# A change to a kernel

A Trainium2 kernel in raw Bass. Each change is traced through the code before it is run; then its result is given, and at the end why.

## The inputs

From the reference program:

~~~python
D_MODEL = 1024
BATCH = 1
SEQ = 512
DEPTH = 1
N_META = 16
BLOCK = 128
MLA_HEADS = 8
QK_NOPE = 64
QK_ROPE = 32
V_HEAD = 64
Q_LORA = 256
KV_LORA = 128
ROPE_THETA = 10000.0
MLA_WIDTH = MLA_HEADS * V_HEAD
CONV_CH = 512
CONV_K = 31
CONV_WIDTH = CONV_CH
MIX_WIDTH = MLA_WIDTH + CONV_WIDTH
IN_COLS = 2 * CONV_CH + Q_LORA + KV_LORA + QK_ROPE
N_KEYS = 128
N_EXPERTS = N_KEYS * N_KEYS
PEER_HEADS = 8
PEER_DK = 128
PEER_DK_HALF = PEER_DK // 2
PEER_TOPK = 16
PEER_CHUNK = 128
NORM_EPS = 1e-6
N_HEADS = 16
HEAD_DIM = 64
ATTN_WIDTH = N_HEADS * HEAD_DIM
KV_LATENT = 128
IDX_HEADS = 8
IDX_DIM = 64
TOPK_MAX = 256
Q_BLOCK = 128
RNN_WIDTH = 1024
RNN_BLOCKS = 16
RNN_BLOCK_DIM = RNN_WIDTH // RNN_BLOCKS
CONV_WIDTH_2 = 4
LRU_C = 8.0
SPLITS = (ATTN_WIDTH, KV_LATENT, IDX_HEADS * IDX_DIM, IDX_DIM, IDX_HEADS, ATTN_WIDTH, RNN_WIDTH, RNN_WIDTH, 2 * D_MODEL)
IN_WIDTH = sum(SPLITS)
_drawn_inputs = setup_inputs
def setup_inputs(seed=0):
    out = dict(first_inputs(seed))
    for name, value in second_inputs(seed + 1).items():
        if name != "x":
            out[name + "_2"] = value
    return out
def setup_inputs(seed=0):
    import zlib
    import numpy as np
    out = dict(_drawn_inputs(seed))
    spreads = {}
    factors = {'g_q': 3.404,
     'g_conv_ln': 2.803,
     'b_conv_ln': 3.157,
     'g_out_attn': 3.22,
     'g_out_conv': 3.092,
     'g_ffn_norm': 5.393,
     'norm_gain_2': 3.874,
     'b_merge_2': 28.15,
     'kv_norm_gain_2': 8.0,
     'idx_ln_gain_2': 5.772,
     'idx_ln_bias_2': 6.702,
     'conv_b_2': 7.345,
     'b_rg_a_2': 64.0,
     'b_rg_x_2': 64.0,
     'final_norm_gain_2': 31.141}
    for name, (base, spread) in spreads.items():
        noise = np.random.default_rng([zlib.crc32(name.encode()), seed]).standard_normal(out[name].shape)
        drawn = base * np.exp(spread * noise) if base else spread * noise
        out[name] = __import__('jax').numpy.asarray(drawn.astype(out[name].dtype))
    for name, factor in factors.items():
        out[name] = (out[name] * factor).astype(out[name].dtype)
    return out
~~~

## The kernel

This version passes the check below. Parts that the changes do not touch are left out, as marked.

~~~python
from contextlib import ExitStack
import numpy as np
import concourse.bass as bass
from concourse import mybir
F32 = mybir.dt.float32
F32R = mybir.dt.float32r
BF16 = mybir.dt.bfloat16
U32 = mybir.dt.uint32
ALU = mybir.AluOpType
ACT = mybir.ActivationFunctionType
AX = mybir.AxisListType
D = 1024
META = 16
S = 512
T = META + S
KT = D // 128
# ... lines 17 to 89 left out
    def tell(self, *events):
        self.count += self.step
        for event in events:
            self.counts[event] = self.count
        return self.sem, self.step
    def at(self, *event):
        event = event[0] if len(event) == 1 else event
        return self.sem, self.counts[event] if self.planned else 1
# ... lines 98 to 103 left out
def build_program(nc, hT, wstream, gains, consts, trig, w_uq, w_ukv, keys, w_uk, w_uv, w_rg, u_rows, v_rows, out):
# ... lines 105 to 109 left out
    def signal(name, step=1):
        s = Signal(ctx.enter_context(nc.semaphore(name)), step)
        signals.append(s)
        return s
    def sb(stack, name, shape, dt=F32):
        return stack.enter_context(nc.sbuf_tensor(name, shape, dt))
    banks = [ctx.enter_context(nc.psum_tensor(f"bank{i}", [128, 512], F32)) for i in range(4)]
# ... lines 117 to 124 left out
    below_XL = sb(ctx, "below_XL", [128, KT, T])
# ... lines 126 to 130 left out
    ident = cst[:, 0:128]
# ... lines 132 to 138 left out
    st = sb(ctx, "st", [128, 4, 8])
    st_gg = sb(ctx, "st_gg", [128, 8])
    tmp = [sb(ctx, f"tmp{i}", [128, T]) for i in range(3)]
    sq = [sb(ctx, f"sq{i}", [128, T]) for i in range(2)]
    tmps = tmp + sq
    diag = sb(ctx, "diag", [128, 5, 128])
    rb = sb(ctx, "rb", [128, T])
# ... lines 146 to 148 left out
    def g(name, i=0):
        c = GCOL[name] + i
        return gn[:, c:c + 1]
    A = ExitStack()
# ... lines 153 to 155 left out
    cq = sb(A, "cq", [128, 3, T])
# ... lines 157 to 168 left out
    co = sb(A, "co", [128, 4, 512])
    AH = ExitStack()
    CHI = sb(AH, "CHI", [128, 4, 512], F32R)
# ... lines 172 to 275 left out
    def gated_of(c):
        return tmp[2][:, 0:512] if c == 0 else qT[:, c - 1, :]
# ... lines 278 to 287 left out
    st_a = [signal(f"st_a{i}", 16) for i in range(3)]
    ld_g = [signal(f"ld_g{i}", 16) for i in range(3)]
    ld_a = [signal(f"ld_a{i}", 16) for i in range(5)]
    st_out = signal("st_out", 16)
    w_hi, w_lo, w_lo_dve = signal("w_hi"), signal("w_lo"), signal("w_lo_dve")
# ... lines 293 to 298 stand in the diff
    scaled = signal("scaled")
    pad_done, consts_made = signal("pad_done"), signal("consts_made")
    z_out, rope_step, latent_norm = signal("z_out"), signal("rope_step"), signal("latent_norm")
    gate_in, gate_sig, conv_in = signal("gate_in"), signal("gate_sig"), signal("conv_in")
# ... lines 303 to 307 left out
    conv_mean, conv_step, conv_silu = signal("conv_mean"), signal("conv_step"), signal("conv_silu")
# ... lines 309 to 318 left out
        signal(x) for x in ("picked", "row_gelu", "row_sum_out", "row_sum_mm"))
# ... lines 320 to 328 left out
        signal(x) for x in ("lat_recip", "lat_norm", "lat_turned", "lat_o", "lat_gated"))
# ... lines 330 to 349 left out
    def q_of(m):
        return sq[0][:, 0:512] if m == 0 else rb[:, 0:512] if m == 1 else qT[:, m, :]
# ... lines 352 to 360 left out
            return row % NEARLY, row - NEARLY if row >= NEARLY else None
        x = row - EARLY_PICKS
        return x % NFETCH, row - NEARLY if x < NEARLY else row - NFETCH if x >= NFETCH else None
    def active(n, i):
# ... lines 365 to 371 stand in the diff
        def take(bank, *freed):
            for s, event in bank_freed.get(bank, ()):
                pe.wait_ge(*s.at(event))
            bank_freed[bank] = freed
        ring = [0]
        def next_bank(name, *freed):
            b = ring[0] % 4
            ring[0] += 1
            take(b, *freed)
            bank_of[name] = banks[b]
            return banks[b]
# ... lines 383 to 403 left out
        def ones_sums(src, n, bank, col, first, name, rows=128, last=False):
# ... lines 405 to 409 left out
        def broadcast(name, n, bank):
            for j, (a, m) in enumerate(token_tiles(n)):
                pe.wait_ge(*spread.at(name, j))
                mm = pe.matmul(bank[:, a:a + m], ones[0:m, :], diag[0:m, j, 0:m], start=True, stop=True)
            mm.then_inc(*bcast.tell(name))
# ... lines 415 to 440 left out
        def third_product():
# ... lines 442 to 446 left out
            for k in range(KT):
                if k == 4:
                    for j, (a, m) in enumerate(token_tiles(T)):
                        o = wide[1][:, a:a + m] if j < 4 else rest_in
                        pe.wait_ge(*spread.at("in", j))
                        mm = pe.matmul(o, ones[0:m, :], diag[0:m, j, 0:m], start=True, stop=True, skip_group_check=True)
                    mm.then_inc(*bcast.tell("in"))
# ... lines 454 to 463 left out
        pe.wait_ge(*added.at("in", 6))
        ones_sums(acc0, T, wide[0], 0, True, ("in", "acc"))
        pe.wait_ge(*squared.at("in", 7))
# ... lines 467 to 469 left out
        pe.wait_ge(*squared.at("q", 0))
        pe.wait_ge(*mean.at("in", 1))
        ones_sums(acc0, T, wide[0], 0, True, ("q", "acc"))
        pe.wait_ge(*squared.at("q", 1))
        ones_sums(sq[1], T, wide[0], 0, False, "q", last=True)
        pe.wait_ge(*squared.at("kv", 0))
        ones_sums(sq[0], T, wide[1], 0, True, "kv", last=True)
        def project_q(hd, bank=banks[2], key=2):
# ... lines 478 to 482 left out
        def project_k(pair, half, bank=banks[2], key=2):
# ... lines 484 to 487 left out
        def scores(n):
# ... lines 489 to 491 left out
            take(f"wide{n % 2}", (softened, n))
# ... lines 493 to 504 left out
        def turn(n):
# ... lines 506 to 508 left out
            take(0, (turned_out, n))
            pe.transpose(wide[0][0:META, 640:768], P[:, 0:META], ident)
            for i in range(qt + 1):
                mm = pe.transpose(banks[0][:, i * 128:i * 128 + 128], P[:, META + i * 128:META + i * 128 + 128], ident)
            mm.then_inc(*turned.tell(n))
# ... lines 514 to 520 stand in the diff
            for v, pt, o in two:
                pe.matmul(o, v[0:META, 0, :], pt[0:META, 512:640], start=True, stop=False, skip_group_check=True)
            for i in range(qt):
                for v, pt, o in two:
                    pe.matmul(o, v[:, 1 + i, :], pt[:, i * 128:i * 128 + 128], start=False, stop=False,
# ... lines 526 to 541 left out
        for c in range(4):
# ... lines 543 to 549 left out
            if c == 3:
# ... lines 551 to 553 left out
                for _ in taps(1, next_bank(("conv", 1), (conv_out, 1))):
                    pass
            product(XH, XL, *halves_of(("b", c), (gate_in, ("u", c))))
            if c == 0:
                pe.wait_ge(*mean.at("kv", 1))
                take("wide0", (latent_norm, 2))
                broadcast("kv", T, wide[0])
            if c == 1:
                pe.wait_ge(*ld_uq.at("uq"))
                pe.wait_ge(*ld_ukv.at("ukv"))
                pe.wait_ge(*latent_norm.at(2))
# ... lines 565 to 567 left out
                for _ in taps(0, next_bank(("conv", 0), (conv_out, 0))):
                    pass
            if c == 2:
                project_k(0, 1, wide[1], "wide1")
                project_q(1, wide[0], "wide0")
        def last_taps():
            for c in (2, 3):
                take(1, (conv_out, c))
# ... lines 576 to 601 stand in the diff
            return (x_hi, ("oc", k)), ((x_lo_pool, x_lo_dve)[k % 2], ("oc", k))
        def attention_ready(k):
            return (x_hi, ("oa", k)), ((x_lo_pool, x_lo_dve)[k % 2], ("oa", k))
        def half_out(half, m):
            n = W_OUT + 4 * (1 - half) + m // 2
            b = (CONV_BANKS if half else ATTENTION_BANKS)[m]
            take(b, (h_added, ("out", half, m)))
            bank_of["out", half, m] = bank = banks[b]
            for k in range(4):
# ... lines 611 to 618 left out
                x1 = CHI[:, k, :] if half else XH[:, k, 0:512]
# ... lines 620 to 629 left out
        conv_mms, half_mms = last_taps(), conv_half()
        for n in range(len(UNITS) + 4):
            if 1 < n < len(UNITS):
                scores(n)
            if 0 < n < 5:
                next(conv_mms, None)
                next(conv_mms, None)
# ... lines 637 to 647 left out
                if n >= step and (n - step) % 8 == 0 and n - step < 32:
                    values(*(n - step + u for u in units))
            if 0 < n < 5:
                next(conv_mms, None)
                next(conv_mms, None)
# ... lines 653 to 666 stand in the diff
        for _ in half_mms:
            pass
        for m in range(8):
            for _ in half_out(0, m):
                pass
        ring[0] += 1 + -ring[0] % 4
        tile[0] = W_Q
        def raw_ready(k):
            return (x_hi, ("raw", k)), (x_lo_dve, ("raw", k))
        for m in range(8):
            product(GH, GL, *full(("qp", m), (qp_made, m)), x_ready=raw_ready if m == 0 else None)
            if m == 0:
                pe.wait_ge(*softened.at(30))
                pe.wait_ge(*turned_out.at(31))
                pe.wait_ge(*added.at("ffn", 6))
                ones_sums(tmp[0], 512, wide[0], 0, True, ("ffn", "acc"))
                pe.wait_ge(*squared.at("ffn", 7))
                ones_sums(sq[0], 512, wide[0], 0, False, "ffn", last=True)
            if m == 1:
                pe.wait_ge(*scaled.at("oa", 3))
                broadcast("ffn", 512, wide[1])
            for k in ((), (), (0,), (1,), (2,), (3,), (4,), (5, 6, 7))[m]:
                pe.wait_ge(*scaled.at("ffn", k))
                pe.transpose(wide[0][:, k * 128:k * 128 + 128], tmps[k % 5][:, 0:FETCH],
                             ident).then_inc(*xtok_mm.tell(k))
        def ffn_ready(k):
            return (x_hi, ("ffn", k)), (x_lo_dve if k % 3 == 1 else x_lo_pool, ("ffn", k))
        def route(tt):
            q0 = tt * 128
            for half in range(2):
                if tt == 0 and half == 0:
                    pe.wait_ge(*rb_ready.at("ffn"))
# ... lines 699 to 802 left out
        for pair in range(4):
# ... lines 804 to 1016 left out
    def scalar(act):
# ... lines 1018 to 1025 left out
        def stream():
            if tile[0] == 0:
                split_hi(1)
            split_hi(tile[0] + 2)
            tile[0] += 1
# ... lines 1031 to 1034 left out
        def square(dst, src, name, k, scale=1.0):
            act.activation(dst, src, ACT.Square, scale=scale).then_inc(*squared.tell((name, k)))
        def to_rb(name, n, bank):
            act.wait_ge(*bcast.at(name))
            act.copy(rb[:, 0:n], bank[:, 0:n]).then_inc(*rb_ready.tell(name))
        def identity(layer, dst=ident_psum):
# ... lines 1041 to 1046 left out
        def square_in(k):
            if k > 2:
                act.wait_ge(*added.at("in", k - 2))
# ... lines 1050 to 1064 left out
        act.wait_ge(*bcast.at("in"))
        act.copy(rb[:, 512:T], rest_in)
        act.copy(rb[:, 0:512], wide[1][:, 0:512]).then_inc(*rb_ready.tell("in"))
        tile[0] = 2
        act.copy(identb[:, :], ident).then_inc(*consts_made.tell("identb"))
        act.copy(cmaskb[:, :], cmask).then_inc(*consts_made.tell("cmaskb"))
# ... lines 1071 to 1078 left out
        act.wait_ge(*added.at("in", 6))
# ... lines 1080 to 1085 left out
        def conv_evict(c):
            act.wait_ge(*tap_mm.at(c))
            act.activation(co[:, c, :], bank_of["conv", c][:, :], ACT.Identity,
                           bias=g("conv_b", c)).then_inc(*conv_out.tell(c))
# ... lines 1090 to 1094 left out
        def project_k(pair, half, bank):
# ... lines 1096 to 1100 left out
            act.copy(kTh[2 * pair % 4 + 1][0:64, a:b], bank[64:128, 0:b - a]).then_inc(*qk_act.tell(("k", pair, half)))
# ... lines 1102 to 1108 left out
        def turn(n):
# ... lines 1110 to 1114 left out
            act.copy(PTb[n % 4][:, 0:cols], banks[0][:, 0:cols]).then_inc(*turned_out.tell(n))
        for c in range(4):
# ... lines 1117 to 1124 left out
            for j, (a, b) in enumerate(CH):
                u = tmp[(2 * c + 1) % 3]
# ... lines 1127 to 1133 left out
                soften(1)
            if c == 1:
                for i in range(5):
                    m = META if i == 0 else 128
                    act.wait_ge(*v_mm.at(i))
# ... lines 1139 to 1173 stand in the diff
                conv_evict(n // 2 + 1)
            if 0 <= n - 3 < len(UNITS):
                turn(n - 3)
            if n < len(UNITS):
                hd, qt = UNITS[n]
                if n > 1:
                    soften(n)
                pair, step = n // 8 + 1, n % 8
                if pair < 4 and step in (0, 2):
                    project_q(2 * pair + step // 2, banks[2])
                elif pair < 4 and step in (4, 5):
                    project_k(pair, step - 4, banks[2])
# ... lines 1186 to 1195 stand in the diff
        roots("oa", 512)
        stream()
        for c in range(4):
            act.wait_ge(*scaled.at("oa", c))
            act.copy(XH[:, c, 0:512], below_XL[:, c, 0:512]).then_inc(*x_hi.tell(("oa", c)))
        for m in range(8):
            if m % 2 == 0:
                stream()
            if m > 0:
                act.wait_ge(*h_added.at("out", 0, m - 1))
                scaled_hi(GH[:, m - 1, :], hx[m - 1], g("g_ffn", m - 1), "raw", m - 1)
                if m > 3:
                    act.wait_ge(*added.at("ffn", m - 3))
                square((tmp[0] if m == 1 else sq[m % 2])[:, 0:512], hx[m - 1], "ffn", m - 1)
        act.wait_ge(*h_added.at("out", 0, 7))
        scaled_hi(GH[:, 7, :], hx[7], g("g_ffn", 7), "raw", 7)
        act.wait_ge(*added.at("ffn", 5))
        square(sq[0][:, 0:512], hx[7], "ffn", 7)
# ... lines 1214 to 1216 left out
        to_rb("ffn", 512, wide[1])
        for k in range(KT):
            act.wait_ge(*scaled.at("ffn", k))
            act.copy(XH[:, k, FETCH:S], tmps[k % 5][:, FETCH:S]).then_inc(*x_hi.tell(("ffn", k)))
# ... lines 1221 to 1224 left out
        act.copy(xtok, wide[0][:, :].rearrange("p (k d) -> p k d", k=KT)).then_inc(*xtok_out.tell("sbuf"))
        act.copy(iota_psum, iota).then_inc(*iota_out.tell("psum"))
# ... lines 1227 to 1275 left out
        act.copy(wide[0][:, :].rearrange("p (k d) -> p k d", k=KT), xtok).then_inc(*xtok_out.tell("psum"))
        act.wait_ge(*scat_mm.at(REST // 4 - 1))
        def final_squares(m):
            act.wait_ge(*h_added.at("V", N_GROUPS - 1, m))
            if m == 0:
                act.wait_ge(*h_added.at("rows"))
                act.wait_ge(*scaled.at("gg"))
            scaled_hi(FH[:, m, :], hx[m], gg[:, m:m + 1], "fresh", m)
            for name, i, scale in (("fin", 0, 1.0), ("fin2", 1, g("g_fin", m))):
                if m > 1:
                    act.wait_ge(*added.at(name, m - 1))
# ... lines 1287 to 1382 left out
        for c in range(8):
# ... lines 1384 to 1395 left out
            act.activation(b2[:, 0:512], bank_of[c, "r"][:, :], ACT.Sigmoid,
                           bias=g("b_a", c)).then_inc(*branch_sig.tell((c, "r")))
            act.wait_ge(*branch_mm.at(c, "i"))
            act.activation(b3[:, 0:512], bank_of[c, "i"][:, :], ACT.Sigmoid,
                           bias=g("b_x", c)).then_inc(*branch_sig.tell((c, "i")))
            if c < 7:
# ... lines 1402 to 1404 left out
                act.activation(mixed[:, c, :], bank_of["mg", c][:, :], ACT.Sigmoid,
                               bias=g("b_merge", 8 + c)).then_inc(*merge_made.tell(c))
# ... lines 1407 to 1410 left out
            act.activation(b3[:, 0:512], b2[:, 0:512], ACT.Tanh,
                           scale=sps[:, 7, c:c + 1]).then_inc(*branch_act.tell((c, "tanh")))
            act.activation(b2[:, 0:512], b2[:, 0:512], ACT.Exp,
                           scale=sps[:, 6, c:c + 1]).then_inc(*branch_act.tell((c, "exp")))
# ... lines 1415 to 1424 left out
        for m in range(7, 8):
            act.wait_ge(*gemm.at("mg", m))
            act.activation(mixed[:, m, :], bank_of["mg", m][:, :], ACT.Sigmoid,
                           bias=g("b_merge", 8 + m)).then_inc(*merge_made.tell(m))
# ... lines 1429 to 1445 left out
        for m in range(EARLY_MERGES):
            stream()
            act.wait_ge(*gemm.at("ma", m))
            act.activation(ma[:, m, :], bank_of["ma", m][:, :], ACT.Sigmoid,
                           bias=g("b_merge", m)).then_inc(*late_out.tell(("ma", m)))
# ... lines 1451 to 1456 left out
        def merge_in(m):
            act.wait_ge(*gemm.at("ma", m))
            act.activation(ma[:, m, :], bank_of["ma", m][:, :], ACT.Identity,
                           bias=g("b_merge", m)).then_inc(*late_out.tell(("ma", m)))
        def gated_hi(c):
            act.wait_ge(*lat_gated.at(c))
            act.copy(XH[:, c, 0:512], gated_of(c)).then_inc(*x_hi.tell(("og", c)))
        latent_q(0)
        for n in range(len(UNITS2) + 7):
# ... lines 1466 to 1486 left out
            if 0 <= n - 4 < len(UNITS2) and UNITS2[n - 4][1] == 3:
# ... lines 1488 to 1491 left out
                act.copy(tmp[hd % 2][:, 0:512], (halves[3], banks[2])[hd % 2][:, :]).then_inc(*lat_o.tell(hd))
# ... lines 1493 to 1495 left out
        def mixed_hi(m):
            act.wait_ge(*mixed_step.at("mix", m))
            act.copy(mixed_high[:, m, :], mixed[:, m, :]).then_inc(*x_hi.tell(("mix", m)))
# ... lines 1499 to 1505 left out
        for m in range(8):
            stream()
            if 0 < m < 6:
                act.wait_ge(*h_added.at("out2", m - 1))
                if m > 3:
                    act.wait_ge(*added.at("end", m - 3))
                square((tmp[0] if m == 1 else sq[m % 2])[:, 0:512], hx[m - 1], "end", m - 1)
        warm_sqrt()
        for x in range(2):
            a, b = 256 * x, 256 * x + 256
            for m in range(5, 8):
                act.wait_ge(*h_added.at("out2", m, x))
                if (m, x) == (7, 0):
                    act.wait_ge(*added.at("end", 3))
                square((tmp[1], tmp[2], sq[0])[m - 5][:, a:b], hx[m][:, a:b], "end", (m, x))
                if (m, x) == (5, 1):
                    act.wait_ge(*mean.at("end", 0))
                    act.sqrt(st[:, 1, 0:2], st[:, 0, 0:2]).then_inc(*root.tell(("end", 0)))
        act.wait_ge(*mean.at("end", 1))
        act.sqrt(st[:, 1, 2:4], st[:, 0, 2:4]).then_inc(*root.tell(("end", 1)))
    def vector(dve):
        def statistic(name, n, bank, col, size, slot, after=None):
            for part, (p, a, b) in enumerate(parts_of(n)):
                if part == 0:
                    dve.wait_ge(*sums.at(name))
                    if after:
                        dve.wait_ge(*spread.at(*after))
                dve.tensor_scalar(st[0:p, 0, a:b], bank[0:p, col + a:col + b], 1.0 / size, EPS, ALU.mult,
                                  ALU.add).then_inc(*mean.tell((name, part)))
                dve.wait_ge(*root.at(name, part))
                dve.reciprocal(st[0:p, slot, a:b], st[0:p, 1, a:b]).then_inc(*inverse.tell((name, part)))
        def mean_of(name, bank, size, after):
            dve.wait_ge(*sums.at(name))
            dve.wait_ge(*spread.at(*after))
            dve.tensor_scalar(st[:, 0, 0:4], bank[:, 0:4], 1.0 / size, EPS, ALU.mult, ALU.add).then_inc(
                *mean.tell((name, 0)))
        def inverse_of(name, slot):
            dve.wait_ge(*root.at(name, 0))
            dve.reciprocal(st[:, slot, 0:4], st[:, 1, 0:4]).then_inc(*inverse.tell((name, 0)))
        def scaled_lo(lo, src, gain, hi, k, name):
# ... lines 1546 to 1560 stand in the diff
        def minus_high(lo, src, hi):
            return dve.tensor_tensor(lo, src, hi.bitcast(F32), ALU.subtract)
        def split_lo(n):
            if on_vector(n):
                dve.wait_ge(*w_hi.at(n))
                minus_high(wl[n % NSPLIT][:, :], wraw[n % NRAW][:, :], wh[n % NSPLIT][:, :]).then_inc(*w_lo_dve.tell(n))
        dve.wait_ge(*ld_gn.at("gn"))
        for k in range(KT):
# ... lines 1569 to 1571 left out
            elif k > 2:
                add_square(acc0, sq[(k - 3) % 2][:, :], "in", k - 2)
        add_square(acc0, sq[1][:, :], "in", 6)
# ... lines 1575 to 1577 left out
        diagonals("in", T, 2, ones_at=ident_first)
        def evict(i):
            for j, (a, b) in enumerate(CH):
                dve.wait_ge(*gemm.at("in", i, j))
                if i == 0:
                    dve.wait_ge(*rb_ready.at("in"))
# ... lines 1584 to 1589 left out
        for j, (a, b) in enumerate(CH):
# ... lines 1591 to 1601 left out
            dve.tensor_tensor(kr[96:128, a:b], kr[64:96, a:b], u[64:96, a:b],
                              ALU.add).then_inc(*rope_step.tell(("twin", j)))
            dve.tensor_tensor(kr[64:96, a:b], kr[64:96, a:b], u[64:96, a:b],
                              ALU.add).then_inc(*rope_step.tell(("kr", j)))
# ... lines 1606 to 1631 left out
        for c in range(4):
            v, u = tmp[(2 * c) % 3], tmp[(2 * c + 1) % 3]
            if c == 0:
                diagonals("q", T, 2, after="in")
                dve.wait_ge(*bcast.at("q"))
                for i in range(2):
                    dve.scalar_tensor_tensor(cqn[:, i, :], cq[:, i, :], g("g_q", i), wide[1][:, 0:T], ALU.mult,
                                             ALU.mult).then_inc(*latent_norm.tell(i))
            for j, (a, b) in enumerate(CH):
                dve.wait_ge(*gemm.at("a", c, j))
                if c > 0:
                    dve.wait_ge(*conv_in.at(c - 1, 1))
# ... lines 1644 to 1648 left out
            if c == 0:
                diagonals("kv", T, 3, after="q")
                dve.wait_ge(*bcast.at("kv"))
                dve.scalar_tensor_tensor(cqn[:, 2, :], cq[:, 2, :], g("g_kv"), wide[0][:, 0:T], ALU.mult,
                                         ALU.mult).then_inc(*latent_norm.tell(2))
            for j, (a, b) in enumerate(CH):
                dve.wait_ge(*gemm.at("b", c, j))
                dve.tensor_tensor(u[:, a:b], bank_of["b", c, j][:, 0:b - a], rb[:, a:b],
# ... lines 1657 to 1659 left out
                dve.tensor_tensor(hc[:, c, PADC + a:PADC + b], v[:, a:b], u[:, a:b],
                                  ALU.mult).then_inc(*conv_in.tell((c, j)))
            if c == 2:
                project_q(1, wide[0])
                copy_kr(1)
            if c == 3:
# ... lines 1666 to 1702 stand in the diff
        def attention_lo(c):
            dve.wait_ge(*x_hi.at("oa", c))
            minus_high(XL[:, c, 0:512], below_XL[:, c, 0:512], XH[:, c, 0:512]).then_inc(*x_lo_dve.tell(("oa", c)))
        def add_half(half, m):
            dve.wait_ge(*gemm.at("out", half, m))
            dve.tensor_tensor(hx[m], bank_of["out", half, m][:, :], hx[m], ALU.add).then_inc(
                *h_added.tell(("out", half, m)))
        for n in range(len(UNITS) + 4):
            if n < len(UNITS):
# ... lines 1712 to 1715 left out
                if pair < 4 and step in (0, 2):
                    if n == 0:
                        dve.wait_ge(*gemm.at("tile", W_OUT - 1))
                    project_q(2 * pair + step // 2, banks[2])
                elif pair == 1 and step in (4, 5):
                    copy_kr(step - 2)
            if 0 < n <= len(UNITS):
                normalize(n - 1)
# ... lines 1724 to 1731 stand in the diff
        diagonals("oa", 512, 2, after="oc")
        add_half(1, 5)
        dve.wait_ge(*bcast.at("oa"))
        for c in range(4):
            dve.scalar_tensor_tensor(below_XL[:, c, 0:512], below_XL[:, c, 0:512], g("g_oa", c), wide[1][:, 0:512],
                                     ALU.mult, ALU.mult).then_inc(*scaled.tell(("oa", c)))
        attention_lo(1)
        attention_lo(3)
        add_half(1, 6)
        add_half(1, 7)
        for m in range(8):
            dve.wait_ge(*h_added.at("out", 1, m))
            add_half(0, m)
            if m > 0:
                scaled_lo(GL[:, m - 1, :], hx[m - 1], g("g_ffn", m - 1), GH[:, m - 1, :], m - 1, "raw")
            if m > 2:
                add_square(tmp[0][:, 0:512], sq[(m - 1) % 2][:, 0:512], "ffn", m - 2)
        scaled_lo(GL[:, 7, :], hx[7], g("g_ffn", 7), GH[:, 7, :], 7, "raw")
        add_square(tmp[0][:, 0:512], sq[1][:, 0:512], "ffn", 6)
        statistic("ffn", 512, wide[0], 0, D, 2, after=("oa", 3))
        diagonals("ffn", 512, 2, after="oa")
        dve.wait_ge(*rb_ready.at("ffn"))
        for k in range(KT):
            if k > 4:
                dve.wait_ge(*xtok_mm.at(k - 5))
                dve.wait_ge(*x_hi.at("ffn", k - 5))
                if (k - 5) % 3 != 1:
                    dve.wait_ge(*x_lo_pool.at("ffn", k - 5))
            dve.scalar_tensor_tensor(tmps[k % 5][:, 0:512], hx[k], g("g_ffn", k), rb[:, 0:512], ALU.mult,
                                     ALU.mult).then_inc(*scaled.tell(("ffn", k)))
            dve.wait_ge(*gemm.at("qp", k))
            dve.tensor_tensor(qp[:, k, :], bank_of["qp", k][:, :], rb[:, 0:512], ALU.mult).then_inc(*qp_made.tell(k))
            if k % 3 == 1:
                dve.wait_ge(*x_hi.at("ffn", k))
                minus_high(XL[:, k, FETCH:S], tmps[k % 5][:, FETCH:S],
                           XH[:, k, FETCH:S]).then_inc(*x_lo_dve.tell(("ffn", k)))
        dve.tensor_scalar(code[:, 0, :], iota[:, 0:16], 1.0, 128.0, ALU.add, ALU.mult).then_inc(*routed.tell("code 0"))
        dve.tensor_scalar(code[:, 1, :], iota[:, 0:16], 128.0, None, ALU.mult).then_inc(*routed.tell("code"))
        def route(tt):
            for half in range(2):
# ... lines 1772 to 1775 left out
                for src, u in units:
                    dve.max(sv[:, u, 0:8], src).then_inc(*routed.tell((tt, "first", u)))
                yield
                for src, u in units:
                    dve.wait_ge(*routed.at(tt, "first", u))
                    dve.max_index(siu[:, u, 0:8], sv[:, u, 0:8], src).then_inc(*routed.tell((tt, "first at", u)))
# ... lines 1782 to 1803 left out
            dve.tensor_tensor(cand[:, :, 0:16], s4[:, :, 0, 0:1].to_broadcast([128, 8, 16]), s4[:, :, 1, :],
                              ALU.add).then_inc(*routed.tell((tt, "row 0")))
            dve.tensor_tensor(cand[:, :, 16:72].rearrange("p h (a b) -> p h a b", a=7),
                              s4[:, :, 0, 1:8].unsqueeze(3).to_broadcast([128, 8, 7, 8]),
                              s4[:, :, 1, 0:8].unsqueeze(2).to_broadcast([128, 8, 7, 8]),
                              ALU.add).then_inc(*routed.tell((tt, "rows 1 to 7")))
            dve.tensor_tensor(cand[:, :, 72:80], s4[:, :, 0, 8:16], s4[:, :, 1, 0:1].to_broadcast([128, 8, 8]),
                              ALU.add).then_inc(*routed.tell((tt, "pairs")))
# ... lines 1812 to 2161 left out
        for n in range(len(UNITS2) + 7):
# ... lines 2163 to 2181 left out
            if 0 <= n - 6 < len(UNITS2) and UNITS2[n - 6][1] == 3 and UNITS2[n - 6][0] % 2:
# ... lines 2183 to 2188 left out
                dve.tensor_tensor(gated_of(c), banks[2][:, :], ga[:, c, :], ALU.mult).then_inc(*lat_gated.tell(c))
        dve.wait_ge(*x_hi.at("og", 7))
        minus_high(XL[:, 7, 0:512], gated_of(7), XH[:, 7, 0:512]).then_inc(*x_lo_dve.tell(("og", 7)))
        def mixed_lo(m):
            dve.wait_ge(*x_hi.at("mix", m))
            minus_high(mixed_low[:, m, :], mixed[:, m, :], mixed_high[:, m, :]).then_inc(*x_lo_dve.tell(("mix", m)))
        for m in range(8):
# ... lines 2196 to 2202 left out
            dve.tensor_tensor(mixed[:, m, :], u, mixed[:, m, :], ALU.add).then_inc(*mixed_step.tell(("mix", m)))
# ... lines 2204 to 2206 left out
        for m in range(5):
            dve.wait_ge(*gemm.at("out2", m))
            dve.tensor_tensor(hx[m], bank_of["out2", m][:, :], hx[m], ALU.add).then_inc(*h_added.tell(("out2", m)))
# ... lines 2210 to 2212 left out
        def last_tokens(m, x):
            a, b = 256 * x, 256 * x + 256
            dve.wait_ge(*gemm.at("out2", m, x))
            dve.tensor_tensor(hx[m][:, a:b], bank_of["out2", m, x][:, 0:256], hx[m][:, a:b],
                              ALU.add).then_inc(*h_added.tell(("out2", m, x)))
        def end_statistic(x):
            c = 2 * x
            if x == 0:
                dve.wait_ge(*ident_out.at("end"))
                dve.wait_ge(*bcast.at("fin"))
            dve.wait_ge(*sums.at("end", x))
            dve.tensor_scalar(st[:, 0, c:c + 2], wide[0][:, c:c + 2], 1.0 / D, EPS, ALU.mult,
                              ALU.add).then_inc(*mean.tell(("end", x)))
            dve.wait_ge(*root.at("end", x))
            dve.reciprocal(st[:, 2, c:c + 2], st[:, 1, c:c + 2]).then_inc(*inverse.tell(("end", x)))
            dve.wait_ge(*inverse.at("end", x))
            for j in range(c, c + 2):
                dve.tensor_scalar(diag[:, j, :], ident_psum, st[:, 2, j:j + 1], None,
                                  ALU.mult).then_inc(*spread.tell(("end", j)))
        def out_tokens(x, *ks):
            a, b = 256 * x, 256 * x + 256
            dve.wait_ge(*bcast.at("end", x))
# ... lines 2235 to 2248 left out
    def gpsimd(pool):
# ... lines 2250 to 2260 left out
        def stream(tiles=1):
            for _ in range(tiles):
                if tile[0] == 0:
                    split_lo(1)
                split_lo(tile[0] + 2)
                tile[0] += 1
        pool.memset(hc[:, :, 0:PADC], 0.0).then_inc(*pad_done.tell("before"))
        pool.memset(hc[:, :, PADC + T:HCOLS], 0.0).then_inc(*pad_done.tell("hc"))
        def tap_weights(c):
            w = gn[:, GCOL["conv_w"] + 32 * c:GCOL["conv_w"] + 32 * c + 32]
            pool.tensor_tensor(tapw[c].rearrange("p (b j) -> p b j", b=32), folded.unsqueeze(1).to_broadcast([128, 32, 32]),
                               w.unsqueeze(2).to_broadcast([128, 32, 32]), ALU.mult).then_inc(*tap_w.tell(c))
        pool.wait_ge(*ld_gn.at("gn"))
        pool.wait_ge(*ld_cst.at("cst"))
        tap_weights(0)
        tap_weights(1)
        stream(11)
# ... lines 2278 to 2288 stand in the diff
        stream(5)
        def splits_of(name, tiles, a=0):
            for k in range(KT):
                if k in tiles:
                    stream()
                if k % 3 != 1:
                    pool.wait_ge(*x_hi.at(name, k))
# ... lines 2296 to 2299 left out
        def route(tt):
            for _ in range(25):
# ... lines 2302 to 2356 left out
        for c in range(7):
            pool.wait_ge(*x_hi.at("og", c))
# ... lines 2359 to 2369 left out
        def stream(tiles=1):
            for _ in range(tiles):
                if tile[0] == 0:
                    load_w(4)
                load_w(tile[0] + 5)
                tile[0] += 1
# ... lines 2376 to 2583 left out
~~~

## The check

Each version is built for the chip and then run in the instruction-level simulator with its race detector on. The run must end, and the outputs must be finite and agree with the reference within bounds. A version can fail by a data race, a semaphore race, a deadlock, NaN or inf, wrong values, a read of memory that it has not written, or a refusal by the build. The simulator fills memory that was never written with NaN and refuses most reads of bytes that still belong to an earlier tile.

## Change 1, to the kernel above

~~~diff
--- before.py
+++ after.py
@@ -293,6 +293,8 @@
     gemm = signal("gemm")
     x_hi, x_lo_dve, x_lo_pool = signal("x_hi"), signal("x_lo_dve"), signal("x_lo_pool")
     squared, added = signal("squared"), signal("added")
+    squared_pool, raw_kept = signal("squared_pool"), signal("raw_kept")
+    biased, gated_conv = signal("biased"), signal("gated_conv")
     sums, mean, root, inverse = signal("sums"), signal("mean"), signal("root"), signal("inverse")
     spread, bcast, rb_ready = signal("spread"), signal("bcast"), signal("rb_ready")
     ident_out = signal("ident_out")
@@ -365,7 +367,7 @@
         return (bank_of["U", 0, i] if n == 0 else tmps[U_AT[n, i] % 5])[:, 0:REST]
     CONV_BANKS, ATTENTION_BANKS = (1, 2, 1, 2, 1, 2, 0, 3), (1, 2, 0, 3, 1, 2, 0, 3)
     def half_steps(n):
-        return 0 if n < 23 else 2 - n % 2
+        return 0 if n < 28 else 2
     def tensor(pe):
         tile = [0]
         bank_freed = {}
@@ -514,7 +516,7 @@
         def values(*units):
             hd, qt = UNITS[units[0]]
             if qt == 0:
-                take(3, (squared, ("oa", hd // 2)))
+                take(3, (raw_kept, hd // 2))
             pe.wait_ge(*turned_out.at(units[1]))
             two = [(vt[:, :, (hd + p) * 64:(hd + p) * 64 + 64], PTb[n % 4],
                     banks[3][64 * p:64 * p + 64, qt * 128:qt * 128 + 128]) for p, n in enumerate(units)]
@@ -576,26 +578,26 @@
                 yield from taps(c, banks[1])
         def conv_norms(n):
             if n == 6:
-                take(1, (rb_ready, "ln"))
+                take(1, (conv_step, ("centred", 3)))
                 for c in range(4):
                     mm = pe.matmul(banks[1][:, :], inv512[:, :], co[:, c, :], start=c == 0, stop=c == 3)
                 mm.then_inc(*conv_mean.tell("mean"))
-            if n == 10:
-                pe.wait_ge(*conv_step.at("centred", 3))
+            if n == 12:
+                take(1, (conv_step, ("ln", 3)))
                 pe.wait_ge(*added.at("ln", 2))
                 ones_sums(cq[:, 1, :], 512, banks[1], 0, True, ("ln", "acc"))
-                pe.wait_ge(*squared.at("ln", 3))
+                pe.wait_ge(*squared_pool.at("ln", 3))
                 ones_sums(sq[0], 512, banks[1], 0, False, "ln", last=True)
-            if n == 12:
+            if n == 14:
                 pe.wait_ge(*mean.at("ln", 0))
                 broadcast("ln", 512, banks[1])
-            if n == 17:
+            if n == 22:
                 take(1, (scaled, ("oc", 3)))
                 pe.wait_ge(*added.at("oc", 2))
                 ones_sums(cq[:, 1, :], 512, banks[1], 0, True, ("oc", "acc"))
-                pe.wait_ge(*squared.at("oc", 3))
+                pe.wait_ge(*squared_pool.at("oc", 3))
                 ones_sums(tmp[0], 512, banks[1], 0, False, "oc", last=True)
-            if n == 19:
+            if n == 24:
                 pe.wait_ge(*mean.at("oc", 0))
                 broadcast("oc", 512, banks[1])
         def conv_ready(k):
@@ -653,14 +655,12 @@
             conv_norms(n)
             for _ in range(half_steps(n)):
                 next(half_mms, None)
-        for _ in range(2):
-            next(half_mms, None)
         pe.wait_ge(*softened.at(31))
         pe.wait_ge(*added.at("oa", 2))
         ones_sums(cq[:, 0, :], 512, wide[1], 0, True, ("oa", "acc"))
-        pe.wait_ge(*squared.at("oa", 3))
+        pe.wait_ge(*squared_pool.at("oa", 3))
         ones_sums(cq[:, 2, :], 512, wide[1], 0, False, "oa", last=True)
-        for _ in range(6):
+        for _ in range(8):
             next(half_mms, None)
         pe.wait_ge(*mean.at("oa", 0))
         broadcast("oa", 512, wide[1])
@@ -1139,35 +1139,20 @@
                     act.copy(vt[0:m, i, :], bank_of["v", i][0:m, :]).then_inc(*v_made.tell(i))
                 conv_evict(0)
         def conv_norms(n):
-            if n == 7:
-                act.wait_ge(*latent_norm.at(2))
-            if n in (7, 8):
-                for c in ((0, 1), (2, 3))[n - 7]:
-                    act.wait_ge(*conv_step.at("centred", c))
-                    if c == 3:
-                        act.wait_ge(*added.at("ln", 1))
-                    square((sq[(c - 1) % 2] if c else cq[:, 1, :])[:, 0:512], co[:, c, :], "ln", c)
-            if n == 10:
+            if n == 12:
                 roots("ln", 512)
-            if n == 12:
+            if n == 15:
                 act.wait_ge(*gate_in.at(("u", 3, 1)))
-                to_rb("ln", 512, banks[1])
-            if n == 14:
-                for c in range(4):
-                    act.wait_ge(*conv_step.at("ln", c))
-                    act.activation(co[:, c, :], co[:, c, :], ACT.Silu, bias=g("b_ln", c)).then_inc(*conv_silu.tell(c))
-            if n in (14, 15):
-                for c in ((0, 1), (2, 3))[n - 14]:
-                    act.wait_ge(*conv_silu.at(c))
-                    if c == 3:
-                        act.wait_ge(*conv_in.at(3, 1))
-                    square((cq[:, 1, :], sq[0], sq[1], tmp[0])[c][:, 0:512], co[:, c, :], "oc", c)
-            if n == 17:
+            if 15 <= n < 19:
+                c = n - 15
+                act.wait_ge(*biased.at(c))
+                act.activation((sq, tmp)[c // 2][c % 2][:, 0:512], co[:, c, :], ACT.Tanh,
+                               scale=0.5).then_inc(*conv_silu.tell(c))
+            if n == 22:
                 roots("oc", 512)
-            if n in (20, 21):
-                for c in ((0, 1), (2, 3))[n - 20]:
-                    act.wait_ge(*scaled.at("oc", c))
-                    act.copy(CHI[:, c, :], co[:, c, :]).then_inc(*x_hi.tell(("oc", c)))
+            if 24 <= n < 28:
+                act.wait_ge(*scaled.at("oc", n - 24))
+                act.copy(CHI[:, n - 24, :], co[:, n - 24, :]).then_inc(*x_hi.tell(("oc", n - 24)))
         act.wait_ge(*gemm.at("tile", W_OUT - 1))
         for n in range(len(UNITS) + 4):
             if n in (3, 5):
@@ -1186,10 +1171,7 @@
             if n - 4 in (7, 15, 23, 31):
                 pair = (n - 4) // 8
                 act.wait_ge(*valued.at(n - 4))
-                act.copy(below_XL[:, pair, 0:512], banks[3][:, :])
-                if pair > 1:
-                    act.wait_ge(*added.at("oa", pair - 1))
-                square(cq[:, 0 if pair == 0 else 2, 0:512], banks[3][:, :], "oa", pair)
+                act.copy(below_XL[:, pair, 0:512], banks[3][:, :]).then_inc(*raw_kept.tell(pair))
             conv_norms(n)
             if n in (6, 9, 29, 34):
                 stream()
@@ -1546,15 +1528,19 @@
             dve.wait_ge(*x_hi.at(name, k))
             dve.scalar_tensor_tensor(lo, src, gain, hi.bitcast(F32), ALU.mult,
                                      ALU.subtract).then_inc(*x_lo_dve.tell((name, k)))
-        def diagonals(name, n, slot, after=None, ones_at=ident):
+        def diagonals(name, n, slot, after=None, ones_at=ident, factor=None):
             if after:
                 dve.wait_ge(*bcast.at(after))
             dve.wait_ge(*inverse.at(name, len(parts_of(n)) - 1))
             for j, (a, m) in enumerate(token_tiles(n)):
-                dve.tensor_scalar(diag[0:m, j, 0:m], ones_at[0:m, 0:m], st[0:m, slot, j:j + 1], None,
-                                  ALU.mult).then_inc(*spread.tell((name, j)))
+                if factor is None:
+                    dve.tensor_scalar(diag[0:m, j, 0:m], ones_at[0:m, 0:m], st[0:m, slot, j:j + 1], None,
+                                      ALU.mult).then_inc(*spread.tell((name, j)))
+                else:
+                    dve.tensor_scalar(diag[0:m, j, 0:m], ones_at[0:m, 0:m], st[0:m, slot, j:j + 1], factor,
+                                      ALU.mult, ALU.mult).then_inc(*spread.tell((name, j)))
         def add_square(acc, q, name, k):
-            dve.wait_ge(*squared.at(name, k))
+            dve.wait_ge(*(squared_pool if name in ("ln", "oc", "oa") else squared).at(name, k))
             if k > 1:
                 dve.wait_ge(*added.at(name, k - 1))
             dve.tensor_tensor(acc, acc, q, ALU.add).then_inc(*added.tell((name, k)))
@@ -1666,37 +1652,41 @@
                 soften(0)
                 soften(1)
         def conv_norms(n):
-            if n in (6, 7):
+            if 6 <= n < 10:
                 dve.wait_ge(*conv_mean.at("mean"))
-                for c in ((0, 1), (2, 3))[n - 6]:
-                    dve.tensor_tensor(co[:, c, :], co[:, c, :], banks[1][:, :],
-                                      ALU.subtract).then_inc(*conv_step.tell(("centred", c)))
-            if n in (8, 9):
-                add_square(cq[:, 1, 0:512], sq[n - 8][:, 0:512], "ln", n - 7)
-            if n == 10:
+                dve.tensor_tensor(co[:, n - 6, :], co[:, n - 6, :], banks[1][:, :],
+                                  ALU.subtract).then_inc(*conv_step.tell(("centred", n - 6)))
+            if n in (10, 11):
+                add_square(cq[:, 1, 0:512], sq[n - 10][:, 0:512], "ln", n - 9)
+            if n == 12:
                 mean_of("ln", banks[1], 512, ("q", 4))
-            if n == 11:
+            if n == 13:
                 inverse_of("ln", 2)
                 diagonals("ln", 512, 2, after="kv")
-            if n in (12, 13):
-                dve.wait_ge(*rb_ready.at("ln"))
-                for c in ((0, 1), (2, 3))[n - 12]:
-                    dve.scalar_tensor_tensor(co[:, c, :], co[:, c, :], g("g_ln", c), rb[:, 0:512], ALU.mult,
-                                             ALU.mult).then_inc(*conv_step.tell(("ln", c)))
-            if n in (15, 16):
-                add_square(cq[:, 1, 0:512], sq[n - 15][:, 0:512], "oc", n - 14)
-            if n == 17:
-                mean_of("oc", banks[1], 512, ("kv", 4))
-            if n == 18:
+            if 14 <= n < 18:
+                c = n - 14
+                dve.wait_ge(*bcast.at("ln"))
+                dve.scalar_tensor_tensor(co[:, c, :], co[:, c, :], g("g_ln", c), banks[1][:, :], ALU.mult,
+                                         ALU.mult).then_inc(*conv_step.tell(("ln", c)))
+            if 16 <= n < 20:
+                c = n - 16
+                dve.wait_ge(*conv_silu.at(c))
+                dve.scalar_tensor_tensor(co[:, c, :], (sq, tmp)[c // 2][c % 2][:, 0:512], 1.0, co[:, c, :], ALU.add,
+                                         ALU.mult).then_inc(*gated_conv.tell(c))
+            if n in (20, 21):
+                add_square(cq[:, 1, 0:512], sq[n - 20][:, 0:512], "oc", n - 19)
+            if n == 22:
+                mean_of("oc", banks[1], 2048, ("kv", 4))
+            if n == 23:
                 inverse_of("oc", 3)
-                diagonals("oc", 512, 3, after="ln")
-            if n in (19, 20):
+                diagonals("oc", 512, 3, after="ln", factor=0.5)
+            if 24 <= n < 28:
+                c = n - 24
                 dve.wait_ge(*bcast.at("oc"))
-                for c in ((0, 1), (2, 3))[n - 19]:
-                    dve.scalar_tensor_tensor(co[:, c, :], co[:, c, :], g("g_oc", c), banks[1][:, :], ALU.mult,
-                                             ALU.mult).then_inc(*scaled.tell(("oc", c)))
-            if n in (21, 22):
-                conv_lo(2 * n - 41)
+                dve.scalar_tensor_tensor(co[:, c, :], co[:, c, :], g("g_oc", c), banks[1][:, :], ALU.mult,
+                                         ALU.mult).then_inc(*scaled.tell(("oc", c)))
+            if n in (27, 28):
+                conv_lo(2 * n - 53)
         def conv_lo(c):
             dve.wait_ge(*x_hi.at("oc", c))
             minus_high(XL[:, 4 + c, 0:512], co[:, c, :], CHI[:, c, :]).then_inc(*x_lo_dve.tell(("oc", c)))
@@ -1724,8 +1714,9 @@
             if n - 4 in (15, 23):
                 add_square(cq[:, 0, 0:512], cq[:, 2, 0:512], "oa", (n - 4) // 8)
             conv_norms(n)
-            if n in (26, 29, 31, 34):
-                add_half(1, (26, 29, 31, 34).index(n))
+            if n in (31, 33, 35):
+                add_half(1, (31, 33, 35).index(n))
+        add_half(1, 3)
         mean_of("oa", wide[1], 512, ("ln", 3))
         add_half(1, 4)
         inverse_of("oa", 2)
@@ -2278,11 +2269,41 @@
         pool.wait_ge(*gemm.at("tile", W_OUT - 1))
         tap_weights(2)
         tap_weights(3)
-        stream(2)
+        stream()
+        def square(dst, src, name, k):
+            pool.tensor_tensor(dst, src, src, ALU.mult).then_inc(*squared_pool.tell((name, k)))
+        pool.wait_ge(*latent_norm.at(2))
+        for c in range(4):
+            pool.wait_ge(*conv_step.at("centred", c))
+            if c == 3:
+                pool.wait_ge(*added.at("ln", 1))
+            square((sq[(c - 1) % 2] if c else cq[:, 1, :])[:, 0:512], co[:, c, :], "ln", c)
+        stream()
+        pool.wait_ge(*raw_kept.at(0))
+        square(cq[:, 0, 0:512], below_XL[:, 0, 0:512], "oa", 0)
+        for c in range(4):
+            pool.wait_ge(*conv_step.at("ln", c))
+            pool.tensor_tensor(co[:, c, :], co[:, c, :], g("b_ln", c).to_broadcast([128, 512]), ALU.add).then_inc(
+                *biased.tell(c))
+            if c > 1:
+                pool.wait_ge(*gated_conv.at(c - 2))
+                square((cq[:, 1, :], sq[0])[c - 2][:, 0:512], co[:, c - 2, :], "oc", c - 2)
+        for c in (2, 3):
+            pool.wait_ge(*gated_conv.at(c))
+            square((sq[1], tmp[0])[c - 2][:, 0:512], co[:, c, :], "oc", c)
+        pool.wait_ge(*raw_kept.at(1))
+        square(cq[:, 2, 0:512], below_XL[:, 1, 0:512], "oa", 1)
+        pool.wait_ge(*raw_kept.at(2))
+        pool.wait_ge(*added.at("oa", 1))
+        square(cq[:, 2, 0:512], below_XL[:, 2, 0:512], "oa", 2)
         for c in (0, 2):
             pool.wait_ge(*x_hi.at("oc", c))
             minus_high(XL[:, 4 + c, 0:512], co[:, c, :], CHI[:, c, :]).then_inc(*x_lo_pool.tell(("oc", c)))
-        stream(2)
+        stream()
+        pool.wait_ge(*raw_kept.at(3))
+        pool.wait_ge(*added.at("oa", 2))
+        square(cq[:, 2, 0:512], below_XL[:, 3, 0:512], "oa", 3)
+        stream()
         for c in (0, 2):
             pool.wait_ge(*x_hi.at("oa", c))
             minus_high(XL[:, c, 0:512], below_XL[:, c, 0:512], XH[:, c, 0:512]).then_inc(*x_lo_pool.tell(("oa", c)))
~~~

### Trace

1. Inventory, in diff order.
   - Signals: `squared_pool`, `raw_kept`, `biased`, `gated_conv` added.
   - `half_steps`: 2 per trip from n = 28, formerly 1 or 2 from n = 23.
   - PE: bank 3 is freed by `raw_kept`. Bank 1 is freed by `("centred", 3)`, then `("ln", 3)`, then `("oc", 3)`. Norm steps move to n = 12, 14, 22, 24. After the loop there are 8 half steps.
   - ACT: its ln, oc and oa squares go, as does the copy to `rb`. `Tanh` with scale 0.5 runs at n = 15..18 into `sq[0]`, `sq[1]`, `tmp[0]`, `tmp[1]`. `raw_kept` is told after the bank 3 copy. The CHI copies move to n = 24..27.
   - DVE: `diagonals` gains `factor`, and `add_square` waits on `squared_pool` for ln, oc and oa. Centring is at n = 6..9, ln scaling at 14..17, gating at 16..19, oc sums at 20 and 21, oc scaling at 24..27, `conv_lo` at 27 and 28. `add_half` is moved.
   - Pool: squares, bias adds and four single `stream()` calls.

2. Arithmetic. After the bias, co = x. ACT gives tanh(x/2), and DVE forms (tanh + 1)·x = 2·silu(x). The squares sum to 4·Σsilu². `mean_of("oc", banks[1], 2048, ...)` divides by 4·512, giving the mean of silu² before EPS is added. `factor=0.5` in the diagonal cancels the 2 in co. The values agree with the old formula.

3. Operand legality. The Pool operands are `co`, `cq`, `sq`, `tmp`, `below_XL` and gain columns, all SBUF. The Trainium skill's GPSIMD reference bars that engine from PSUM, and the old oa squares read `banks[3]`; the new ones read `below_XL[:, pair, 0:512]`, written by the ACT copy that tells `raw_kept`. The new DVE product reads one PSUM tensor, `banks[1]`, plus an SBUF tensor. Nothing illegal here.

4. Bank 1. Mean at n = 6; the take at n = 12 waits for centred 3 (DVE n = 9). The ln sums occupy columns that `mean_of` reads, and PE waits `mean.at("ln", 0)` before the n = 14 broadcast. DVE reads the bank at n = 14..17; the take at n = 22 waits for `("ln", 3)`. The first conv half bank, at n = 28, waits for `scaled ("oc", 3)`, DVE n = 27. Ordered throughout.

5. Scratch buffers for ln. Pool writes `cq[1]`, `sq[0]`, `sq[1]`, and `sq[0]` again for c = 3. Does the last overwrite an unread square? It waits `added.at("ln", 1)`, told by DVE at n = 10 after reading `sq[0]`. The first writes wait `latent_norm.at(2)`, which follows the q and kv sums. Closed.

6. Scratch for oc. Tanh 0 goes to `sq[0]`; DVE reads it at gating 0, n = 16. Pool square oc 1 reuses `sq[0]` after `gated_conv` 1. Tanh 1 in `sq[1]` is read at gating 1, before square oc 2 after gating 2. Tanh 2 in `tmp[0]` is read at gating 2, before square oc 3 after gating 3. Tanh 3 uses `tmp[1]`; DVE's gate loop has finished with it before ln 3, but whether `project_q` uses it is in lines left out.

7. Pool's order, from the added lines, with the `squared_pool` counts: ln 0..3 give 1..4; `stream()`; oa 0 gives 5; the bias loop gives oc 0 = 6 and oc 1 = 7; then
   `for c in (2, 3): pool.wait_ge(*gated_conv.at(c))` gives oc 2 = 8 and oc 3 = 9; only then
   `pool.wait_ge(*raw_kept.at(1))` and `square(cq[:, 2, 0:512], below_XL[:, 1, 0:512], "oa", 1)`, which gives 10.

8. Early DVE trips against that order. At n = 10, `add_square` for ln 1 needs count 2, and Pool reaches it from centrings 0 and 1. At n = 12, the mean needs PE sums, which need count 4, and all four centrings are done by n = 9. At n = 16, DVE does ln 2, then gating 0, waiting for Tanh 0 (ACT n = 15), which waits for `biased` 0, which needs ln 0 from n = 14. Pool's wait for gating 0 comes after it has told `biased` 2. At n = 17, ln 3 and gating 1; at n = 18, gating 2. Each has its producer issued ahead.

9. DVE trip n = 19. The loop's order is printed:
   `if n - 4 in (15, 23): add_square(cq[:, 0, 0:512], cq[:, 2, 0:512], "oa", (n - 4) // 8)` and after it `conv_norms(n)`.
   For n = 19, n − 4 = 15, so k = 15 // 8 = 1. `add_square` begins with a wait on `squared_pool.at("oa", 1)`, the value 10. The gating for c = 3 is at n = 19 too: `if 16 <= n < 20: c = n - 16`, told through `gated_conv.tell(c)`. It lies inside `conv_norms(19)`, behind the `add_square`.

10. Can Pool reach 10 without that gating? `pool.wait_ge(*gated_conv.at(3))` stands before square oc 3 and hence before oa 1. `gated_conv` is told only by DVE, once per c, so at that point it stands at 3 and the wait needs 4. DVE waits for Pool's tenth square; Pool waits for DVE's fourth gating. Both are waits on in-order instruction streams, and no other engine increments either semaphore. In the old code ACT made the oa square, with no wait on DVE's n = 19 conv work, so no such cycle existed. The cycle holds on every schedule.

11. Remaining places, briefly. The added conv half adds at n = 31, 33, 35 and after the loop match 4 units done only if `half_out` yields four times; those lines are left out. ACT still calls `stream()` at n = 29 while the first conv tile is now consumed later; whether that split waits for it depends on left-out lines. Pool's four single streams total the former 2 + 2.

12. Weighing. The math and most buffer reuse hold. The certain fault is the DVE and Pool cycle at n = 19, `squared_pool ("oa", 1)` against `gated_conv 3`. Possible faults around `tmp[1]` or the ACT stream are uncertain and mostly lie near or after it. The forecast is a run that never ends.

Verdict before the run: it deadlocks (chance of passing: 3 in 100).

### Result

The version deadlocked.

~~~text
DeadlockException: Deadlock detected!
simulate(): machine quiescent with 13 timeline(s) still parked — deadlock:
  Core 0: DVE waits for PL, PL waits for DVE.
  Core 0: DVE is stuck at I-13715 (TensorTensor, kernel.py:1546): squared_pool (Sem147) is 8 and must be >= 10. PL I-22073 (TensorTensor, kernel.py:2274) would add 1, but PL is stuck at it; 3 more instructions would add to it.
  Core 0: PL is stuck at I-22073 (TensorTensor, kernel.py:2274): gated_conv (Sem150) is 3 and must be >= 4. DVE I-13717 (TensorScalarPtr, kernel.py:1674) would add 1, but comes 1 instruction after I-13715, where DVE is stuck.
  Core 0: ACT is stuck at I-18445 (EventSemaphore, just before kernel.py:1107): row_max (Sem177) is 20 and must be >= 21. DVE I-13720 (TensorReduce, kernel.py:1609) would add 1, but comes 3 instructions after I-13715, where DVE is stuck; 11 more instructions would add to it.
  Core 0: PE is stuck at I-1247 (Matmult, kernel.py:488): qk_act (Sem174) is 14 and must be >= 15. ACT I-18450 (TensorCopy, kernel.py:1101) would add 1, but 
~~~

## Trying a fix

Step 9 found it. `squared_pool` is 8 because Pool needs `gated_conv` 4 for `oc` 3 and DVE needs 10 for `oa` 1. Gating must precede `add_square`. The later `half_steps` likely strands ACT's stream at 29 on a tile that PE finishes at 31, so that call moves too.

~~~diff
--- before.py
+++ after.py
@@ -1174,5 +1174,5 @@
                 act.copy(below_XL[:, pair, 0:512], banks[3][:, :]).then_inc(*raw_kept.tell(pair))
             conv_norms(n)
-            if n in (6, 9, 29, 34):
+            if n in (6, 9, 32, 34):
                 stream()
         roots("oa", 512)
@@ -1712,7 +1712,7 @@
             if 0 < n <= len(UNITS):
                 normalize(n - 1)
+            conv_norms(n)
             if n - 4 in (15, 23):
                 add_square(cq[:, 0, 0:512], cq[:, 2, 0:512], "oa", (n - 4) // 8)
-            conv_norms(n)
             if n in (31, 33, 35):
                 add_half(1, (31, 33, 35).index(n))
~~~

At trip 19 DVE now tells the fourth `gated_conv` before it waits, so Pool can reach square 10; `raw_kept` 1 comes from ACT's own trip 19. At trip 27 the swapped order needs only CHI copies already issued. The order of `added` counts is unchanged. The stream at 32 keeps its count of calls. The main risk is the ring of split tiles in left-out lines, especially the call at 34, and a race in scratch that the deadlock hid. Chance of passing: 77 in 100.

The patched version passed the check.

The pass confirms, in the simulator, that gating 3 told before the wait for `oa` 1 breaks the cycle; the patched version was not run on a chip. The swap cures the fault, keeps the whole change and only places the `oa` sums later in DVE's trips 19 and 27. Moving ACT's stream from 29 to 32 rested on a guess at left-out lines. No run tested it alone, so its need is not proven.

## Why change 1 failed

The rule is in-order issue on each engine: the Trainium skill's PSUM page calls the VectorE and GpSimdE queues strict FIFO. A wait at the head of either queue therefore holds back every increment behind it, and two such waits that need each other's later work never end. Before the change ACT made the `oa` 1 square, without waiting for DVE's n = 19 conv work. A chip would hang too (not run).

The trace in hindsight. Steps 7, 9 and 10 decide the case, and they hold.

The pass settles, for the simulator, step 6's doubt on `tmp[1]` and step 11's on the `add_half` schedule, since both remain in the patched version. Both rested on left-out lines. Step 11's doubt on ACT's `stream()` at n = 29 is not settled: the patched version moves that call, and the failing run stopped earlier.

To carry over. When work moves to another in-order engine, write out that engine's new order and check each consumer's wait against it: a consumer that waits for a late item must not stand ahead of its own step that an earlier item needs.
